# A change to a kernel

A Trainium2 kernel in raw Bass. Each change is traced through the code before it is run; then its result is given, and at the end why.

## The inputs

From the reference program:

~~~python
D_MODEL = 1024
BATCH = 1
SEQ = 256
DEPTH = 2
N_HEADS = 8
N_KV_HEADS = 2
HEAD_DIM = 128
Q_GROUP = N_HEADS // N_KV_HEADS
WINDOW = 128
BLOCK = 128
ROPE_THETA = 500000.0
ROPE_DIM = HEAD_DIM // 4
D_RNN = D_MODEL
N_RNN_BLOCKS = 4
RNN_BLOCK_W = D_RNN // N_RNN_BLOCKS
RNN_CONV_W = 4
RG_C = 8.0
D_FF = 3 * D_MODEL
FFN_CONV_W = 3
D_PLE = 256
LN_EPS = 1e-5
DN_ALPHA = (2 * DEPTH) ** 0.25
DN_BETA = (8 * DEPTH) ** -0.25
Q_WIDTH = N_HEADS * HEAD_DIM
KV_WIDTH = N_KV_HEADS * HEAD_DIM
IN_SIZES = (Q_WIDTH, KV_WIDTH, KV_WIDTH, D_RNN, D_RNN, D_MODEL, D_MODEL)
D_IN = sum(IN_SIZES)
kernel_name = "hybrid_swa_rglru_bidir_encoder"
_drawn_inputs = setup_inputs
def setup_inputs(seed: int = 0) -> dict:
    key = jax.random.key(seed)
    ks = jax.random.split(key, 32)
    f32 = jnp.float32
    L = DEPTH
    def nrm(k, shape, scale):
        return jax.random.normal(k, shape, f32) * scale
    rad = jax.random.uniform(ks[10], (L, 2, D_RNN), f32, 0.9, 0.999)
    return {
        "x": jax.random.normal(ks[0], (BATCH, SEQ, D_MODEL), f32),
        "p": jax.random.normal(ks[1], (DEPTH, BATCH, SEQ, D_PLE), f32),
        "ln_in_g": 1.0 + nrm(ks[2], (D_MODEL,), 0.02),
        "ln_in_b": nrm(ks[3], (D_MODEL,), 0.02),
        "w_in": nrm(ks[4], (L, D_MODEL, D_IN), D_MODEL ** -0.5),
        "attn_sink": nrm(ks[5], (L, N_HEADS), 0.5),
        "rnn_conv_w": nrm(ks[6], (L, 2, RNN_CONV_W, D_RNN), RNN_CONV_W ** -0.5),
        "rnn_conv_b": nrm(ks[7], (L, 2, D_RNN), 0.02),
        "rg_w_a": nrm(ks[8], (L, 2, N_RNN_BLOCKS, RNN_BLOCK_W, RNN_BLOCK_W), RNN_BLOCK_W ** -0.5),
        "rg_b_a": nrm(ks[9], (L, 2, D_RNN), 0.02),
        "rg_w_x": nrm(ks[11], (L, 2, N_RNN_BLOCKS, RNN_BLOCK_W, RNN_BLOCK_W), RNN_BLOCK_W ** -0.5),
        "rg_b_x": nrm(ks[12], (L, 2, D_RNN), 0.02),
        "rg_lambda": jnp.log(rad) - jnp.log1p(-rad),
        "w_proj_attn": nrm(ks[13], (L, Q_WIDTH, D_MODEL), Q_WIDTH ** -0.5),
        "w_proj_rnn": nrm(ks[14], (L, D_RNN, D_MODEL), D_RNN ** -0.5),
        "w_out": nrm(ks[15], (L, D_MODEL, D_MODEL), DN_BETA * D_MODEL ** -0.5),
        "ln1_g": 1.0 + nrm(ks[16], (L, D_MODEL), 0.02),
        "ln1_b": nrm(ks[17], (L, D_MODEL), 0.02),
        "w_up": nrm(ks[18], (L, D_MODEL, 2 * D_FF), D_MODEL ** -0.5),
        "ffn_conv_w": nrm(ks[19], (L, FFN_CONV_W, D_FF), FFN_CONV_W ** -0.5),
        "ffn_conv_b": nrm(ks[20], (L, D_FF), 0.02),
        "w_down": nrm(ks[21], (L, D_FF, D_MODEL), DN_BETA * D_FF ** -0.5),
        "w_ple": nrm(ks[22], (L, D_PLE, D_MODEL), DN_BETA * D_PLE ** -0.5),
        "w_ple_gate": nrm(ks[23], (L, D_MODEL, D_MODEL), D_MODEL ** -0.5),
        "ln2_g": 1.0 + nrm(ks[24], (L, D_MODEL), 0.02),
        "ln2_b": nrm(ks[25], (L, D_MODEL), 0.02),
    }
def setup_inputs(seed=0):
    import zlib
    import numpy as np
    out = dict(_drawn_inputs(seed))
    spreads = {}
    factors = {'ln_in_g': 2.684,
     'attn_sink': 64.0,
     'rnn_conv_b': 5.351,
     'rg_b_a': 41.678,
     'rg_b_x': 31.023,
     'ffn_conv_b': 8.0,
     'ln_in_b': 4.951}
    for name, (base, spread) in spreads.items():
        noise = np.random.default_rng([zlib.crc32(name.encode()), seed]).standard_normal(out[name].shape)
        drawn = base * np.exp(spread * noise) if base else spread * noise
        out[name] = __import__('jax').numpy.asarray(drawn.astype(out[name].dtype))
    for name, factor in factors.items():
        out[name] = (out[name] * factor).astype(out[name].dtype)
    return out
~~~

## The kernel

This version passes the check below. Parts that the changes do not touch are left out, as marked.

~~~python
from contextlib import ExitStack
import numpy as np
import concourse.bass as bass
from concourse import mybir
F32 = mybir.dt.float32
F32R = mybir.dt.float32r
I32 = mybir.dt.int32
ALU = mybir.AluOpType
ACT = mybir.ActivationFunctionType
AX_X = mybir.AxisListType.X
P = 128
DEPTH, SEQ, D = 2, 256, 1024
HEADS, KV_HEADS, HEAD_DIM = 8, 2, 128
GROUP = HEADS // KV_HEADS
# ... lines 15 to 20 left out
KT = D // P
# ... lines 22 to 28 left out
LN_EPS = 1e-5
# ... lines 30 to 39 left out
UNITS = {
# ... lines 41 to 71 left out
W_SLOTS = 5
STATE_HOME, RNN_HOME = W_SLOTS, W_SLOTS + 1
HOMES = W_SLOTS + 2
# ... lines 75 to 83 left out
    at = n - ITEM[l, "q0", 0]
# ... lines 85 to 91 left out
HOME, FORMER, LOADED = [], [], []
# ... lines 93 to 160 left out
QK_PAIRS = (4, 0, 1, 2, 3)
GROUPS = 2 * RNN_BLOCKS // 2
ROUNDS = KV_HEADS * TT
LAST_PIECES = ((0, 512), (512, 768), (768, 1024))
# ... lines 165 to 170 stand in the diff
    rope_step=6, qk_turned=5, qk_ready=5,
    scores=ROUNDS, soft_step=6 * ROUNDS, exp_done=5 * ROUNDS, probs=ROUNDS, probs_turned=ROUNDS,
    probs_back=ROUNDS, mixed=ROUNDS, attn_hi=ROUNDS, attn_ready=ROUNDS,
    param_step=16, param_exp=1, conv_base=8, conv_step=48, rin_hi=8, rin_ready=8,
    decay=16, pair_ready=8, m2_done=8, gated=8, root=GROUPS, rg_step=3 * GROUPS, scanned=GROUPS,
# ... lines 176 to 180 left out
def hybrid_encoder(nc, a, out):
    with ExitStack() as ctx:
        def sb(name, shape, dt=F32):
            return ctx.enter_context(nc.sbuf_tensor("sb_" + name, shape, dt))
        def sem(name):
            return ctx.enter_context(nc.semaphore(name))
# ... lines 187 to 192 left out
        w_lo, at = sb_at("w_lo", [P, W_SLOTS, 2048], F32R)
        raw = again("raw", [P, W_SLOTS, 2048], F32, at)
        x_both = sb("x_both", [P, KT, 2, SEQ], F32R)
        x_hi, x_lo = x_both[:, :, 0, :], x_both[:, :, 1, :]
        a_hi = sb("a_hi", [P, KT, SEQ], F32R)
        a_lo = sb("a_lo", [P, KT, SEQ], F32R)
        r_hi = sb("r_hi", [P, KT, SEQ], F32R)
        r_lo, at = sb_at("r_lo", [P, KT, SEQ], F32R)
        r_raw = again("r_raw", [P, KT * SEQ], F32, at)
        h = sb("h", [P, TT, D])
        lnp = sb("lnp", [P, 2, D])
        qk, at = sb_at("qk", [P, TT, QK_HEADS, HEAD_DIM])
        v_hi = again("v_hi", [P, TT, KV_HEADS, HEAD_DIM], F32R, at + 4 * KT * SEQ)
        v, at = sb_at("v", [P, TT, KV_HEADS, HEAD_DIM])
        v_lo = again("v_lo", [P, TT, KV_HEADS, HEAD_DIM], F32R, at)
        qkT, at = sb_at("qkT", [P, QK_HEADS, SEQ], F32R)
# ... lines 209 to 212 left out
        hb, at = sb_at("hb", [P, KT, SEQ])
# ... lines 214 to 217 left out
        soft = sb("soft", [P, GROUP, SEQ])
        pT, at = sb_at("pT", [P, TT, GROUP, P])
        p_hi = again("p_hi", [P, TT, GROUP, P], F32R, at)
        scan_in, at = sb_at("scan_in", [P, 2, 4, SEQ])
# ... lines 222 to 243 left out
        raw_at = [raw[:, i] for i in range(W_SLOTS)] + [whole(hb[:, :, :]), r_raw[:, :]]
        hi_at = [w_hi[:, i] for i in range(W_SLOTS)] + [scan_hi[:, :], whole(r_hi[:, :, :])]
        lo_at = [w_lo[:, i] for i in range(W_SLOTS)] + [hb_lo[:, :], whole(r_lo[:, :, :])]
        masks = sb("masks", [P, 2, P])
        ident = sb("ident", [P, P])
        st = sb("st", [P, TT, 4, 6])
        mv = sb("mv", [P, TT, 8])
# ... lines 251 to 253 left out
        s_raw = [sem(f"raw_loaded{i}") for i in range(HOMES)]
        s_emptied = [sem(f"bank_emptied{i}") for i in range(4)]
        s_split = sem("split")
        s_hi_part = sem("hi_part")
        s_products = sem("products")
        s_ln_step = sem("ln_step")
        s_ln_norm = sem("ln_norm")
        s_x_turned = sem("x_turned")
        s_x_hi = sem("x_hi")
# ... lines 263 to 289 left out
        s_root = sem("root")
# ... lines 291 to 306 left out
        s_f_ready = sem("f_ready")
        s_added = sem("added")
        s_ple_step = sem("ple_step")
# ... lines 310 to 315 stand in the diff
        s_small = sem("rnn_params_loaded")
        s_ffnp = sem("ffn_params_loaded")
        s_p = sem("p_loaded")
        s_const = sem("constants")
# ... lines 320 to 325 left out
        def value(name, l, count):
            return l * PER[name] + count + BASE.get(name, 0)
# ... lines 328 to 342 left out
        def first_norm_bank(row, c):
            return bank_of(0, f"q{c}", 1) if row else misc[:, 2 + c, :]
        def qk_lo_of(pair):
            first = 2 * pair
            if first < HEADS:
                return a_lo[:, first:first + 2, :]
# ... lines 349 to 355 stand in the diff
            def item_source(n):
                l, name, part = ITEMS[n]
                kind, src, first = UNITS[name]
# ... lines 359 to 369 left out
            def load_item(n):
                former = FORMER[n]
                if former == "state":
                    sp.wait_ge(s_rnn_ready, value("rnn_ready", ITEMS[n][0], 2))
                elif former == "rnn":
                    sp.wait_ge(s_products, PRODUCT[ITEMS[n][0], "pr1", 1])
                elif former is not None:
                    sp.wait_ge(s_products, last_product(former))
                home = HOME[n]
                parts = item_source(n)
                step = item_size(n) // len(parts)
                for i, src in enumerate(parts):
                    dst = raw_at[home][:, i * step:(i + 1) * step].rearrange("p (k n) -> p k n", k=src.shape[1])
                    sp.dma_start(dst, src).then_inc(s_raw[home], 16)
            def load_norm(l, n):
                if n == 0:
                    sp.wait_ge(s_ln_norm, value("ln_norm", l, 0))
# ... lines 387 to 401 stand in the diff
                for n in range(head + 1, head + 3):
                    load_item(n)
                sp.wait_ge(s_rnn_ready, value("rnn_ready", l, 0))
                sp.dma_start(rnnp[:], a["rnnp"][bass.ds(l, 1)].rearrange("a p d k c -> p (a d) k c")
                             ).then_inc(s_small, 16)
                sp.dma_start(sink[:], a["attn_sink"][bass.ds(l, 1)].to_broadcast((P, HEADS))).then_inc(s_small, 16)
                for n in range(head + 3, ITEM[l, "gr0", 0]):
                    load_item(n)
                sp.wait_ge(s_f_ready, value("f_ready", l, 0))
                sp.dma_start(ffnp[:], a["ffnp"][bass.ds(l, 1)].rearrange("a p k c -> p (a k) c")
# ... lines 412 to 415 left out
                sp.dma_start(p_in, a["p"][bass.ds(l, 1), 0].rearrange("a (t q) c -> q (a t) c", q=P)
# ... lines 417 to 419 left out
            sp.wait_ge(s_ln_norm, value("ln_norm", DEPTH, 0))
            sp.dma_start(lnp[:], a["ln"][2 * DEPTH:2 * DEPTH + 1].to_broadcast((P, 2, D))).then_inc(s_lnp, 16)
            for t in range(TT):
                for i, (begin, end) in enumerate(LAST_PIECES):
                    sp.wait_ge(s_last_ready, len(LAST_PIECES) * t + i + 1)
                    sp.dma_start(out[0, t * P:(t + 1) * P, begin:end], h[:, t, begin:end]).then_inc(s_out, 16)
# ... lines 426 to 435 stand in the diff
                                    base=0, pattern=[[-1, P]], channel_multiplier=1).then_inc(s_const, 1)
            nc.gpsimd.affine_select(out=masks[:, 1, :], in_=masks[:, 1, :], compare_op=ALU.is_ge, fill=MASKED,
                                    base=0, pattern=[[1, P]], channel_multiplier=-1).then_inc(s_const, 1)
        @block.tensor
        def _(pe):
# ... lines 441 to 444 left out
            def weights(l, name, part):
                n = ITEM[l, name, part]
                pe.wait_ge(s_split, n + 1)
                return hi_at[HOME[n]], lo_at[HOME[n]]
            def token_part(l, name, hh, t, left):
# ... lines 450 to 452 left out
                for k in range(4):
                    kk = 4 * hh + k
                    cols = slice(512 * k, 512 * k + 512)
# ... lines 456 to 569 left out
                            pe.wait_ge(s_f_ready, value("f_ready", l, 2 * LAST + 2))
                        down_part(l, LAST, 1, t, [c]).then_inc(s_products, 1)
                        if (t, c) == (1, 0) and l + 1 < DEPTH:
                            turn_h(l + 1, 0, 0, [1])
# ... lines 574 to 581 stand in the diff
                if first:
                    pe.wait_ge(s_emptied[RING[l, name, t][0]], free(l, name, t))
                if x is x_hi:
                    pe.wait_ge(s_x_hi, value("x_hi", l, ready))
                else:
                    x_ready(l, ready)
# ... lines 588 to 596 stand in the diff
                    last = nc.tensor.matmul(bank_of(l, name, t), x_hi[:, 4 * hh + k, t * P:(t + 1) * P],
# ... lines 598 to 618 stand in the diff
                    high_passes(l, "q1", 1, t, 2 + 2 * t)
                for name in ("q0", "q1"):
                    low_pass(l, name, 0, 0)
                    low_pass(l, name, 0, 1).then_inc(s_products, 1)
                    low_pass(l, name, 1, 0).then_inc(s_products, 1)
                    low_pass(l, name, 1, 1).then_inc(s_products, 1)
            def query_units(l):
                x = (x_hi, x_lo)
                x_ready(l, 1)
                token_part(l, "q0", 0, 0, x)
                x_ready(l, 2)
                token_part(l, "q0", 1, 0, x).then_inc(s_products, 1)
                turn_h(l, 0, 1, [0])
                token_part(l, "q1", 0, 0, x)
                turn_h(l, 0, 1, [1])
                x_ready(l, 3)
                token_part(l, "q0", 0, 1, x).then_inc(s_products, 1)
                x_ready(l, 4)
                token_part(l, "q0", 1, 1, x).then_inc(s_products, 1)
                token_part(l, "q1", 0, 1, x).then_inc(s_products, 1)
                for t in range(TT):
                    token_part(l, "q1", 1, t, x).then_inc(s_products, 1)
# ... lines 641 to 646 left out
            def turn_h(l, norm, t, halves=(0, 1)):
                for c in halves:
                    pe.wait_ge(s_ln_norm, value("ln_norm", l, 2 * (TT * norm + t) + c + 1))
# ... lines 650 to 663 left out
            def scores(l, r):
# ... lines 665 to 672 left out
                for i in range(GROUP):
                    head = GROUP * g + i
                    last = three(misc[:, i // 2, SEQ * (i % 2):SEQ * (i % 2 + 1)],
                                 [x[:, head, b * P:(b + 1) * P] for x in (qkT, a_lo)], keys, True, True)
                last.then_inc(s_scores, 1)
            def turn_probs(l, r):
# ... lines 679 to 683 left out
                for kb in range(TT):
                    for i in range(GROUP):
                        last = turn(misc[:, 2 + kb, i * P:(i + 1) * P], soft[:, i, kb * P:(kb + 1) * P])
                last.then_inc(s_probs_turned, 1)
            def mix_values(l, r):
                pe.wait_ge(s_v_ready, value("v_ready", l, 1))
                pe.wait_ge(s_probs_lo, value("probs_lo", l, r + 1))
                for kb in range(TT):
                    last = three(misc[:, 2, :], [x[:, kb, r // TT, :] for x in (v_hi, v_lo)],
# ... lines 693 to 700 stand in the diff
                rnn = (r_hi, r_lo)
                if l == 0:
                    first_query_units(l)
# ... lines 704 to 706 left out
                for i, name in enumerate(WITH_BLOCK):
                    half = feature_half if UNITS[name][0] == "feature" else mixer_token_half
                    half(l, name, 0)
# ... lines 710 to 714 left out
                    half(l, name, 1)
# ... lines 716 to 775 left out
                last_down_units(l)
        @block.scalar
        def _(act):
# ... lines 779 to 790 stand in the diff
                    split[0] += 1
            def x_parts(l, count, banks, scale):
                for i, (t, c) in enumerate(banks):
                    act.wait_ge(s_x_turned, value("x_turned", l, count + i + 1))
                    nc.scalar.activation(x_hi[:, 4 * c:4 * c + 4, t * P:(t + 1) * P], misc[:, 2 * t + c, :].rearrange("p (k t) -> p k t", k=4), ACT.Copy,
                                         scale=scale).then_inc(s_x_hi, 1)
# ... lines 797 to 852 left out
            def root(l, g):
                act.wait_ge(s_m2_done, value("m2_done", l, 2 * g + 2))
                nc.scalar.activation(root_m[:, :, :], root_m[:, :, :], ACT.Sqrt, scale=0.25).then_inc(s_root, 1)
# ... lines 856 to 875 left out
            def take_second(l, j, unit, hh):
# ... lines 877 to 883 left out
                nc.scalar.copy(half_of(name)[:, hh], ring[:, pair:pair + 2, SEQ:2 * SEQ]).then_inc(s_taken, 1)
# ... lines 885 to 912 left out
            def unit_out(l, name):
                for t in range(TT):
                    if name in ("q0", "q1"):
                        i = int(name[1])
                        out_of(l, name, t, qk[:, t, 4 * i:4 * i + 4, :].rearrange("p h d -> p (h d)"), ACT.Copy)
                    elif name == "kv":
                        act.wait_ge(s_products, PRODUCT[l, "kv", t])
                        nc.scalar.copy(qk[:, t, HEADS:QK_HEADS, :].rearrange("p h d -> p (h d)"),
                                       bank_of(l, "kv", t)[:, 0:KV_WIDTH])
                        nc.scalar.copy(v[:, t].rearrange("p h d -> p (h d)"),
# ... lines 923 to 929 left out
                out_of(l, f"xr{unit}", hh, xT[:, at:at + 2, :].rearrange("p k s -> p (k s)"), ACT.Copy)
            def yr_out(l, unit, hh, func):
                at = 4 * unit + 2 * hh
# ... lines 933 to 950 stand in the diff
                    act.dma_start(rope[:], a["rope"]).then_inc(s_rope, 16)
                split_to(l, "q0", 1)
                unit_out(l, "q0")
                split_to(l, "q1", 0)
                act.wait_ge(s_param_step, value("param_step", l, 1))
                nc.scalar.activation(lam_t[:, 1], lam_t[:, 0], ACT.Exp).then_inc(s_param_exp, 1)
                split_to(l, "q1", 1)
                unit_out(l, "q1")
# ... lines 959 to 1063 left out
                if l + 1 < DEPTH:
                    split_to(l + 1, "q1", 0, 0)
            for t in range(TT):
                act.wait_ge(s_last_step, LAST_STEPS * t + 8)
                nc.scalar.activation(mv[:, t, 2:3], mv[:, t, 2:3], ACT.Sqrt).then_inc(s_last_root, 1)
        @block.vector
        def _(dve):
            def split_lo(n):
                home, size = HOME[n], item_size(n)
                dve.wait_ge(s_hi_part, n + 1)
                nc.vector.tensor_tensor(lo_at[home][:, 0:size], raw_at[home][:, 0:size],
                                        hi_at[home][:, 0:size].bitcast(F32), ALU.subtract).then_inc(s_split, 1)
            split = [0]
            def split_to(l, name, part, ahead=AHEAD):
                while split[0] <= min(ITEM[l, name, part] + ahead, len(ITEMS) - 1):
                    split_lo(split[0])
                    split[0] += 1
            def norm_step(l, n, t, k):
                dve.wait_ge(s_ln_step, value("ln_step", l, STATS_DONE[n][t] + k))
            def norm_stats(l, n, t, c):
                nc.vector.bn_stats(st[:, t, c, :], h[:, t, 512 * c:512 * c + 512]).then_inc(s_ln_step, 1)
# ... lines 1085 to 1090 stand in the diff
                nc.vector.bn_aggr(mv[:, t, 0:2], st[:, t, 0:2]).then_inc(s_ln_step, 1)
                norm_step(l, n, t, 1)
                mean, var = mv[:, t, 0:1], mv[:, t, 1:2]
                var_eps, nhalf, y, u = (mv[:, t, i:i + 1] for i in range(2, 6))
                nc.vector.tensor_scalar(var_eps, var, LN_EPS, None, ALU.add).then_inc(s_ln_step, 1)
                nc.vector.tensor_scalar(nhalf, var, LN_EPS, -0.5, ALU.add, ALU.mult).then_inc(s_ln_step, 1)
                norm_step(l, n, t, 2)
                nc.vector.tensor_scalar(y.bitcast(I32), var_eps.bitcast(I32), -0.5, RSQRT_MAGIC,
                                        ALU.mult, ALU.add).then_inc(s_ln_step, 1)
                for i in range(3):
                    norm_step(l, n, t, 4 + 2 * i)
                    nc.vector.scalar_tensor_tensor(out=u, in0=y, scalar=y, in1=nhalf, op0=ALU.mult,
                                                   op1=ALU.mult).then_inc(s_ln_step, 1)
                    norm_step(l, n, t, 5 + 2 * i)
                    nc.vector.scalar_tensor_tensor(out=y, in0=u, scalar=1.5, in1=y, op0=ALU.add,
                                                   op1=ALU.mult).then_inc(s_ln_step, 1)
            def norm_apply(l, n, t):
                mean, y = mv[:, t, 0:1], mv[:, t, 4:5]
# ... lines 1109 to 1126 stand in the diff
                        dve.wait_ge(s_ple_step, value("ple_step", l, 0))
                    dve.wait_ge(s_products, PRODUCT[l - 1, f"d{LAST}", (t, c)])
                    at = h[:, t, 512 * c:512 * c + 512]
                    nc.vector.tensor_tensor(at, at, misc[:, 2 * t + c, :], ALU.add).then_inc(s_added, 1)
                    dve.wait_ge(s_added, value("added", l - 1, 2 * t + c + 1))
                norm_stats(l, 0, t, c)
            def last_norm(t):
                def step(k):
                    dve.wait_ge(s_last_step, LAST_STEPS * t + k)
                if t == 0:
                    dve.wait_ge(s_ple_step, value("ple_step", DEPTH, 0))
                if t == 1:
                    dve.wait_ge(s_products, PRODUCT[DEPTH - 1, f"d{LAST - 1}", 1])
                    at = h[:, 1, 512:1024]
                    nc.vector.tensor_tensor(at, at, misc[:, 3, :], ALU.add).then_inc(s_last_columns, 1)
                for i, (begin, end) in enumerate(LAST_PIECES):
# ... lines 1143 to 1151 left out
                    nc.vector.tensor_tensor(at, at, bank, ALU.add).then_inc(s_last_step, 1)
                    step(2 * i + 1)
                    nc.vector.bn_stats(st[:, t, i, :], at).then_inc(s_last_step, 1)
                step(2 * len(LAST_PIECES))
                nc.vector.bn_aggr(mv[:, t, 0:2], st[:, t, 0:len(LAST_PIECES)]).then_inc(s_last_step, 1)
                step(7)
                mean, var = mv[:, t, 0:1], mv[:, t, 1:2]
                root, nhalf, y, u = (mv[:, t, i:i + 1] for i in range(2, 6))
                nc.vector.tensor_scalar(root, var, LN_EPS, None, ALU.add).then_inc(s_last_step, 1)
                nc.vector.tensor_scalar(nhalf, var, LN_EPS, -0.5, ALU.add, ALU.mult).then_inc(s_last_step, 1)
                dve.wait_ge(s_lnp, 32 * DEPTH)
                def centred(c):
                    at = slice(512 * c, 512 * c + 512)
                    nc.vector.scalar_tensor_tensor(out=h[:, t, at], in0=h[:, t, at], scalar=mean, in1=lnp[:, 0, at],
                                                   op0=ALU.subtract, op1=ALU.mult).then_inc(s_last_step, 1)
                centred(0)
                dve.wait_ge(s_last_root, t + 1)
                nc.vector.reciprocal(y, root).then_inc(s_last_step, 1)
# ... lines 1170 to 1177 left out
                for begin, end in LAST_PIECES:
                    nc.vector.scalar_tensor_tensor(out=h[:, t, begin:end], in0=h[:, t, begin:end], scalar=y,
                                                   in1=lnp[:, 1, begin:end], op0=ALU.mult,
                                                   op1=ALU.add).then_inc(s_last_ready, 1)
            def x_parts(l, count, banks, scale):
                for i, (t, c) in enumerate(banks):
                    dve.wait_ge(s_x_hi, value("x_hi", l, count + i + 1))
                    nc.vector.scalar_tensor_tensor(
                        out=x_lo[:, 4 * c:4 * c + 4, t * P:(t + 1) * P],
                        in0=misc[:, 2 * t + c, :].rearrange("p (k t) -> p k t", k=4), scalar=scale,
                        in1=x_hi[:, 4 * c:4 * c + 4, t * P:(t + 1) * P].bitcast(F32),
                        op0=ALU.mult, op1=ALU.subtract).then_inc(s_x_ready, 1)
            def params(l):
# ... lines 1191 to 1200 left out
                nc.vector.tensor_scalar(z2, e, 2.0, None, ALU.add).then_inc(s_param_step, 1)
                dve.wait_ge(s_param_step, value("param_step", l, 3))
                nc.vector.reciprocal(z2, z2).then_inc(s_param_step, 1)
# ... lines 1204 to 1217 left out
                nc.vector.scalar_tensor_tensor(out=coef[:, 1], in0=poly, scalar=-8.0, in1=low, op0=ALU.mult,
                                               op1=ALU.add).then_inc(s_param_step, 1)
                dve.wait_ge(s_param_step, value("param_step", l, 15))
                nc.vector.tensor_scalar(coef[:, 0], coef[:, 1], -1.0, None, ALU.mult).then_inc(s_param_step, 1)
            def rotate(l):
# ... lines 1223 to 1229 left out
                nc.vector.tensor_tensor(x1, rope_t[0][:, 0], rope_t[0][:, 1], ALU.subtract).then_inc(s_rope_step, 1)
                nc.vector.tensor_tensor(x2, rope_t[1][:, 0], rope_t[1][:, 1], ALU.add).then_inc(s_rope_step, 1)
            def qk_lo(l, steps):
                for i in steps:
                    dve.wait_ge(s_qk_ready, value("qk_ready", l, i + 1))
                    pair = QK_PAIRS[i]
                    nc.vector.tensor_tensor(qk_lo_of(pair), misc[:, min(i, 3), :].rearrange("p (h s) -> p h s", h=2),
                                            qkT[:, 2 * pair:2 * pair + 2, :].bitcast(F32),
                                            ALU.subtract).then_inc(s_qk_lo_ready, 1)
            def softmax_max(l, r):
# ... lines 1240 to 1244 left out
                nc.vector.tensor_tensor(other, other, mask, ALU.add).then_inc(s_soft_step, 1)
# ... lines 1246 to 1264 left out
            def v_low(l):
                dve.wait_ge(s_v_hi, value("v_hi", l, 1))
                nc.vector.tensor_tensor(v_lo[:, :, :, :].rearrange("p t h d -> p (t h d)"),
                                        v[:, :, :, :].rearrange("p t h d -> p (t h d)"),
                                        v_hi[:, :, :, :].rearrange("p t h d -> p (t h d)").bitcast(F32),
                                        ALU.subtract).then_inc(s_v_ready, 1)
            def probs_low(l, r):
# ... lines 1272 to 1274 left out
                nc.vector.tensor_tensor(p_lo[:, :, :, :].rearrange("p a g t -> p (a g t)"),
                                        misc[:, 2:4, :].rearrange("p a n -> p (a n)"),
                                        p_hi[:, :, :, :].rearrange("p a g t -> p (a g t)").bitcast(F32),
                                        ALU.subtract).then_inc(s_probs_lo, 1)
            def attn_out(l, r):
# ... lines 1280 to 1282 left out
                nc.vector.tensor_tensor(a_lo[at], misc[:, 2, :].rearrange("p (i t) -> p i t", i=GROUP), a_hi[at].bitcast(F32),
                                        ALU.subtract).then_inc(s_attn_ready, 1)
            def conv(l, i):
                direction, b = divmod(i, RNN_BLOCKS)
                dve.wait_ge(s_conv_base, value("conv_base", l, i + 1))
                for k in range(1, CONV_W):
                    for j in range(2):
# ... lines 1290 to 1294 left out
                        nc.vector.scalar_tensor_tensor(
                            out=xc[:, i % 2, j, to], in0=xT[:, ft, frm], scalar=rnnp[:, direction, ft, k:k + 1],
                            in1=xc[:, i % 2, j, to], op0=ALU.mult, op1=ALU.add).then_inc(s_conv_step, 1)
            def conv_lo(l, i):
                b = i % RNN_BLOCKS
                dve.wait_ge(s_rin_hi, value("rin_hi", l, i + 1))
                nc.vector.tensor_tensor(r_lo[:, 2 * b:2 * b + 2, :], xc[:, i % 2], r_hi[:, 2 * b:2 * b + 2, :].bitcast(F32),
                                        ALU.subtract).then_inc(s_rin_ready, 1)
            def gate_input(l, i):
# ... lines 1304 to 1307 left out
                nc.vector.scalar_tensor_tensor(out=state[:, 2 * b:2 * b + 2, :], in0=tx[:, i % 2], scalar=1.0,
                                               in1=xc[:, i % 2], op0=ALU.add, op1=ALU.mult).then_inc(s_gated, 1)
# ... lines 1310 to 1314 left out
            def scan(l, g):
# ... lines 1316 to 1318 left out
                dve.wait_ge(s_root, value("root", l, g + 1))
# ... lines 1320 to 1328 left out
                nc.vector.tensor_tensor_scan(flat, decays, flat, 0.0, ALU.mult, ALU.add).then_inc(s_scanned, 1)
            def rnn_out(l, c):
                at = slice(4 * c, 4 * c + 4)
                dve.wait_ge(s_scanned, value("scanned", l, 3 + c))
                nc.vector.tensor_tensor(hf[:, at, :], hf[:, at, :], hb[:, at, :], ALU.add).then_inc(s_rnn_step, 1)
# ... lines 1334 to 1339 left out
            def rnn_lo(l, c):
                at = slice(4 * c, 4 * c + 4)
                dve.wait_ge(s_rnn_hi, value("rnn_hi", l, c + 1))
                nc.vector.tensor_tensor(r_lo[:, at, :], hf[:, at, :], r_hi[:, at, :].bitcast(F32),
                                        ALU.subtract).then_inc(s_rnn_ready, 1)
# ... lines 1345 to 1350 left out
            def merge_second(l, j, unit, hh):
# ... lines 1352 to 1354 left out
                for d in range(2):
                    key = (l, name, (hh, d))
                    nc.vector.tensor_tensor(both[:, d, :], both[:, d, :], bank_of(*key)[:, 0:SEQ], ALU.add).then_inc(
# ... lines 1358 to 1362 left out
            def outer_taps(l, j, hh):
# ... lines 1364 to 1366 left out
                for d in range(2):
                    ft = 4 * j + 2 * hh + d
                    nc.vector.scalar_tensor_tensor(
                        out=c[:, d, 1:SEQ], in0=gate[:, d, 0:SEQ - 1], scalar=ffnp[:, ft, 0:1],
                        in1=c[:, d, 1:SEQ], op0=ALU.mult, op1=ALU.add).then_inc(s_tap_step, 1)
                for d in range(2):
                    ft = 4 * j + 2 * hh + d
                    dve.wait_ge(s_tap_step, value("tap_step", l, 6 * j + 3 * hh + d + 1))
                    last = nc.vector.scalar_tensor_tensor(
                        out=c[:, d, 0:SEQ - 1], in0=gate[:, d, 1:SEQ], scalar=ffnp[:, ft, 2:3],
                        in1=c[:, d, 0:SEQ - 1], op0=ALU.mult, op1=ALU.add)
# ... lines 1378 to 1383 left out
            def hidden_lo(l, j, hh):
                dve.wait_ge(s_f_hi, value("f_hi", l, 2 * j + hh + 1))
                at = slice(4 * (j % 2) + 2 * hh, 4 * (j % 2) + 2 * hh + 2)
                nc.vector.tensor_tensor(a_lo[:, at, :], tmp[:, hh + 2 * (j % 2)], a_hi[:, at, :].bitcast(F32),
                                        ALU.subtract).then_inc(s_f_ready, 1)
            def out_proj(l, c, t):
# ... lines 1390 to 1392 left out
                nc.vector.scalar_tensor_tensor(out=at, in0=at, scalar=ALPHA, in1=bank_of(*key), op0=ALU.mult,
                                               op1=ALU.add).then_inc(s_emptied[RING[key][0]], 1)
            for begin, count in ((s_ln_norm, 1), (s_rnn_ready, 1), (s_f_ready, 1),
                                 (s_gated, 1), (s_m2_done, 1), (s_scanned, 1), *((s, 1) for s in s_emptied)):
# ... lines 1397 to 1413 stand in the diff
                    add_ffn(l, 1, 1)
                    norm_rest(l, 0, 1)
                x_parts(l, 2, [(1, 0), (1, 1)], 1.0)
                split_to(l, "q0", 1)
                params(l)
                split_to(l, "q1", 0)
                split_to(l, "q1", 1)
# ... lines 1421 to 1472 left out
                for c in range(2):
# ... lines 1474 to 1479 left out
                    for t in range(TT):
                        at = (slice(None), t, slice(512 * c, 512 * c + 512))
                        nc.vector.tensor_tensor(ga[at], ga[at], gr[at], ALU.add).then_inc(s_merge, 1)
# ... lines 1483 to 1486 left out
                nc.vector.tensor_tensor(whole(a_lo[:, 0:2, :]), misc[:, 1, :], whole(a_hi[:, 0:2, :]).bitcast(F32),
                                        ALU.subtract).then_inc(s_p_ready, 1)
# ... lines 1489 to 1510 left out
                for j in range(FF_GROUPS):
# ... lines 1512 to 1526 left out
                    if j == 1:
# ... lines 1528 to 1530 left out
                        nc.vector.scalar_tensor_tensor(out=flat, in0=gr.rearrange("p t n -> p (t n)"), scalar=1.0,
                                                       in1=flat, op0=ALU.add, op1=ALU.mult).then_inc(s_ple_step, 1)
                    if j == 2:
# ... lines 1534 to 1536 left out
                        nc.vector.scalar_tensor_tensor(out=h_flat, in0=h_flat, scalar=ALPHA, in1=flat, op0=ALU.mult,
                                                       op1=ALU.add).then_inc(s_ple_step, 1)
# ... lines 1539 to 1577 left out
~~~

## The check

Each version is built for the chip and then run in the instruction-level simulator with its race detector on. The run must end, and the outputs must be finite and agree with the reference within bounds. A version can fail by a data race, a semaphore race, a deadlock, NaN or inf, wrong values, a read of memory that it has not written, or a refusal by the build. The simulator fills memory that was never written with NaN and refuses most reads of bytes that still belong to an earlier tile.

## Change 1, to the kernel above

~~~diff
--- before.py
+++ after.py
@@ -165,6 +165,7 @@
 LAST_STEPS = 14
 LN_REST = 12
 LN_STEPS = 2 + LN_REST
+FIRST_MISSING = LN_STEPS - 10
 STATS_DONE = ((2, LN_STEPS + 2), (2 * LN_STEPS + 2, 3 * LN_STEPS + 2))
 PER = dict(
     qk_lo_ready=5, probs_lo=ROUNDS, v_ready=1, v_hi=1, ln_step=2 * TT * LN_STEPS, ln_norm=4 * TT, x_turned=3 * 4, x_hi=3 * 4, x_ready=3 * 4,
@@ -310,6 +311,11 @@
         s_h = [sem(f"h_loaded{t}") for t in range(TT)]
         s_lnp = sem("lnp_loaded")
         s_ln_row = sem("first_ln_row_loaded")
+        s_ln_hi = sem("first_ln_rows_hi")
+        s_ln_lo = sem("first_ln_rows_lo")
+        s_pick = sem("first_ln_row_picks")
+        s_first_root = sem("first_norm_root")
+        s_h_first = sem("h_loaded_first_half")
         s_ln_spread = sem("first_ln_spread")
         s_raw_first = sem("first_raw_half_loaded")
         s_hi_first = sem("first_hi_half")
@@ -349,7 +355,11 @@
             return a_hi[:, 0:HEADS, :].rearrange("p (g i) s -> p g i s", g=KV_HEADS)[:, :, 0, :]
         def wide_half(j, name, hh):
             return 4 * j + 2 * "gv".index(name[0]) + hh + 1
-        ones = soft[0:1, 0, 0:P]
+        ln_rows = lnp[0:4, 0, 0:512]
+        ln_hi = a_hi[0:4, 0:2, :].rearrange("p k s -> p (k s)")
+        ln_lo = a_lo[0:4, 0:2, :].rearrange("p k s -> p (k s)")
+        pick = a_hi[0:4, 2:4, :].rearrange("p k s -> p (k s)")
+        pick_f32 = soft[0:4, 0:2, :].rearrange("p g s -> p (g s)")
         block = ctx.enter_context(nc.Block())
         @block.sync
         def _(sp):
@@ -387,15 +397,15 @@
                 else:
                     sp.wait_ge(s_rnn_ready, value("rnn_ready", l, 2))
                 sp.dma_start(lnp[:], a["ln"][bass.ds(2 * l + n, 1)].to_broadcast((P, 2, D))).then_inc(s_lnp, 16)
-            sp.dma_start(h[:, 0, :], a["x"][0, 0:P, :]).then_inc(s_h[0], 16)
+            sp.dma_start(h[:, 0, 0:512], a["x"][0, 0:P, 0:512]).then_inc(s_h_first, 16)
+            sp.dma_start(h[:, 0, 512:D], a["x"][0, 0:P, 512:D]).then_inc(s_h[0], 16)
             for l in range(DEPTH):
                 head = ITEM[l, "q0", 0]
                 if l == 0:
                     for i, signal in enumerate((s_raw_first, s_raw[HOME[0]])):
                         dst = raw_at[HOME[0]][:, 1024 * i:1024 * i + 1024].rearrange("p (k n) -> p k n", k=2)
                         sp.dma_start(dst, item_source(0)[0][:, 2 * i:2 * i + 2]).then_inc(signal, 16)
-                        if i == 0:
-                            sp.dma_start(h[:, 1, :], a["x"][0, P:SEQ, :]).then_inc(s_h[1], 16)
+                    sp.dma_start(h[:, 1, :], a["x"][0, P:SEQ, :]).then_inc(s_h[1], 16)
                 else:
                     load_item(head)
                     load_norm(l, 0)
@@ -426,10 +436,12 @@
             sp.wait_ge(s_out, 16 * TT * len(LAST_PIECES))
         @block.gpsimd
         def _(pool):
-            nc.gpsimd.memset(ones, 1.0).then_inc(s_const, 1)
+            nc.gpsimd.memset(pick_f32, 0.0).then_inc(s_const, 1)
             nc.gpsimd.memset(ident[:], 0.0).then_inc(s_const, 1)
             nc.gpsimd.memset(masks[:], 0.0).then_inc(s_const, 1)
             pool.wait_ge(s_const, 3)
+            nc.gpsimd.affine_select(out=pick_f32, in_=pick_f32, compare_op=ALU.not_equal, fill=1.0, base=0,
+                                    pattern=[[-1, 4], [0, P]], channel_multiplier=1).then_inc(s_const, 1)
             nc.gpsimd.affine_select(out=ident[:], in_=ident[:], compare_op=ALU.not_equal, fill=1.0, base=0,
                                     pattern=[[-1, P]], channel_multiplier=1).then_inc(s_const, 1)
             nc.gpsimd.affine_select(out=masks[:, 0, :], in_=masks[:, 0, :], compare_op=ALU.is_ge, fill=MASKED,
@@ -574,8 +586,8 @@
             def high_pass(l, name, hh, t, ready, x, ks=range(4)):
                 n = ITEM[l, name, hh]
                 hi = hi_at[HOME[n]]
-                if n == 0 and ks[-1] < 2:
-                    pe.wait_ge(s_hi_first, 1)
+                if l == 0 and n < 3 and ks[-1] < 2:
+                    pe.wait_ge(s_hi_first, n + 1)
                 else:
                     pe.wait_ge(s_hi_part, n + 1)
                 first = hh == 0 and x is x_hi and ks[0] == 0
@@ -588,9 +600,9 @@
                 for k in ks:
                     nc.tensor.matmul(bank_of(l, name, t), x[:, 4 * hh + k, t * P:(t + 1) * P],
                                      hi[:, 512 * k:512 * k + 512], start=first and k == ks[0], stop=False)
-            def high_passes(l, name, hh, t, ready):
-                high_pass(l, name, hh, t, ready, x_hi)
-                high_pass(l, name, hh, t, ready, x_lo)
+            def high_passes(l, name, hh, t, ready, ks=range(4)):
+                high_pass(l, name, hh, t, ready, x_hi, ks)
+                high_pass(l, name, hh, t, ready, x_lo, ks)
             def low_pass(l, name, hh, t):
                 hi, lo = weights(l, name, hh)
                 for k in range(4):
@@ -598,21 +610,31 @@
                                             lo[:, 512 * k:512 * k + 512], start=False, stop=hh == 1 and k == 3)
                 return last
             def spread_first_norm():
-                pe.wait_ge(s_ln_row, 16)
+                pe.wait_ge(s_pick, 1)
+                pe.wait_ge(s_ln_hi, 1)
                 for c in range(2):
                     for row in range(2):
-                        nc.tensor.matmul(first_norm_bank(row, c), ones, lnp[0:1, row, 512 * c:512 * c + 512],
-                                         start=True, stop=True).then_inc(s_ln_spread, 1)
+                        i = 2 * row + c
+                        nc.tensor.matmul(first_norm_bank(row, c), pick[:, P * i:P * i + P], ln_hi,
+                                         start=True, stop=False)
+                    if c == 0:
+                        pe.wait_ge(s_ln_lo, 1)
+                    for row in range(2):
+                        i = 2 * row + c
+                        nc.tensor.matmul(first_norm_bank(row, c), pick[:, P * i:P * i + P], ln_lo,
+                                         start=False, stop=True).then_inc(s_ln_spread, 1)
             def first_query_units(l):
                 turn_h(l, 0, 0)
                 high_pass(l, "q0", 0, 0, 1, x_hi, range(0, 2))
                 high_pass(l, "q0", 0, 0, 1, x_hi, range(2, 4))
                 high_pass(l, "q0", 0, 0, 1, x_lo)
-                high_passes(l, "q0", 1, 0, 2)
+                high_passes(l, "q0", 1, 0, 2, range(0, 2))
+                high_passes(l, "q0", 1, 0, 2, range(2, 4))
                 turn_h(l, 0, 1, [0])
-                high_passes(l, "q1", 0, 0, 1)
+                high_passes(l, "q1", 0, 0, 1, range(0, 2))
                 turn_h(l, 0, 1, [1])
                 high_passes(l, "q0", 0, 1, 3)
+                high_passes(l, "q1", 0, 0, 1, range(2, 4))
                 high_passes(l, "q1", 0, 1, 3)
                 high_passes(l, "q0", 1, 1, 4)
                 for t in range(TT):
@@ -693,8 +715,8 @@
                                  [p_hi[:, kb, :, :], p_lo[:, kb, :, :]], kb == 0, kb == TT - 1)
                 last.then_inc(s_mixed, 1)
             pe.sem_inc(s_p_turned, BASE["p_turned"])
-            pe.wait_ge(s_const, 6)
             spread_first_norm()
+            pe.wait_ge(s_const, 7)
             for l in range(DEPTH):
                 x = (x_hi, x_lo)
                 attn = (a_hi, a_lo)
@@ -779,12 +801,22 @@
             def split_hi(n):
                 home, size = HOME[n], item_size(n)
                 act.wait_ge(s_raw[home], LOADED[n])
-                at = slice(1024 if n == 0 else 0, size)
-                nc.scalar.copy(hi_at[home][:, at], raw_at[home][:, at]).then_inc(s_hi_part, 1)
-            def split_first_half():
-                act.wait_ge(s_raw_first, 16)
-                nc.scalar.copy(hi_at[HOME[0]][:, 0:1024], raw_at[HOME[0]][:, 0:1024]).then_inc(s_hi_first, 1)
+                nc.scalar.copy(hi_at[home][:, 0:size], raw_at[home][:, 0:size]).then_inc(s_hi_part, 1)
             split = [0]
+            def split_half(half):
+                n = split[0]
+                home = HOME[n]
+                at = slice(1024 * half, 1024 * half + 1024)
+                if n == 0 and half == 0:
+                    act.wait_ge(s_raw_first, 16)
+                else:
+                    act.wait_ge(s_raw[home], LOADED[n])
+                signal = s_hi_part if half else s_hi_first
+                nc.scalar.copy(hi_at[home][:, at], raw_at[home][:, at]).then_inc(signal, 1)
+                split[0] += half
+            def split_in_halves():
+                split_half(0)
+                split_half(1)
             def split_to(l, name, part, ahead=AHEAD):
                 while split[0] <= min(ITEM[l, name, part] + ahead, len(ITEMS) - 1):
                     split_hi(split[0])
@@ -933,18 +965,26 @@
                 out_of(l, f"yr{unit}", hh, yg[:, at:at + 2, :].rearrange("p k s -> p (k s)"), func)
             def pg_out(l, c, t):
                 out_of(l, f"pg{c}", t, gr[:, t, 512 * c:512 * c + 512], ACT.Tanh, 0.5)
-            act.dma_start(lnp[0:1], a["ln"][0:1]).then_inc(s_ln_row, 16)
+            act.dma_start(ln_rows, a["ln"][0].rearrange("i (c n) -> (i c) n", c=2)).then_inc(s_ln_row, 16)
+            act.wait_ge(s_const, 3)
+            nc.scalar.activation(mv[:, 1, 7:8], masks[:, 0, 0:1], ACT.Sqrt)
+            act.wait_ge(s_const, 4)
+            nc.scalar.copy(pick, pick_f32).then_inc(s_pick, 1)
+            act.wait_ge(s_ln_row, 16)
+            nc.scalar.copy(ln_hi, ln_rows).then_inc(s_ln_hi, 1)
+            act.wait_ge(s_ln_step, value("ln_step", 0, 4))
+            nc.scalar.activation(mv[:, 0, 2:3], mv[:, 0, 2:3], ACT.Sqrt).then_inc(s_first_root, 1)
             for l in range(DEPTH):
                 if l == 0:
-                    split_first_half()
-                    split_to(l, "q0", 0, 0)
+                    split_in_halves()
                 x_parts(l, 0, [(0, 0)], 1.0)
-                if l == 0:
-                    split_to(l, "q0", 1, 0)
                 x_parts(l, 1, [(0, 1)], 1.0)
                 if l == 0:
-                    split_to(l, "q1", 0, 0)
+                    split_in_halves()
+                    split_half(0)
                 x_parts(l, 2, [(1, 0)], 1.0)
+                if l == 0:
+                    split_half(1)
                 x_parts(l, 3, [(1, 1)], 1.0)
                 if l == 0:
                     split_to(l, "q1", 1, 0)
@@ -1085,6 +1125,43 @@
             def norm_rest(l, n, t):
                 norm_root(l, n, t)
                 norm_apply(l, n, t)
+            def first_rows_low():
+                dve.wait_ge(s_ln_hi, 1)
+                nc.vector.tensor_tensor(ln_lo, ln_rows, ln_hi.bitcast(F32), ALU.subtract).then_inc(s_ln_lo, 1)
+            def first_norm():
+                def step(k):
+                    dve.wait_ge(s_ln_step, value("ln_step", 0, k))
+                step(2)
+                nc.vector.memset(mv[:, 0, 6:7], 0.0)
+                nc.vector.bn_aggr(mv[:, 0, 0:2], st[:, 0, 0:2]).then_inc(s_ln_step, 1)
+                step(3)
+                mean, var = mv[:, 0, 0:1], mv[:, 0, 1:2]
+                root, nhalf, y, u = (mv[:, 0, i:i + 1] for i in range(2, 6))
+                nc.vector.tensor_scalar(root, var, LN_EPS, None, ALU.add).then_inc(s_ln_step, 1)
+                nc.vector.tensor_scalar(nhalf, var, LN_EPS, -0.5, ALU.add, ALU.mult).then_inc(s_ln_step, 1)
+                def centred(c):
+                    at = slice(512 * c, 512 * c + 512)
+                    dve.wait_ge(s_ln_spread, 2 * c + 1)
+                    nc.vector.scalar_tensor_tensor(out=h[:, 0, at], in0=h[:, 0, at], scalar=mean,
+                                                   in1=first_norm_bank(0, c), op0=ALU.subtract,
+                                                   op1=ALU.mult).then_inc(s_ln_step, 1)
+                centred(0)
+                dve.wait_ge(s_first_root, 1)
+                nc.vector.reciprocal(y, root).then_inc(s_ln_step, 1)
+                centred(1)
+                step(7)
+                nc.vector.scalar_tensor_tensor(out=u, in0=y, scalar=y, in1=nhalf, op0=ALU.mult,
+                                               op1=ALU.mult).then_inc(s_ln_step, 1)
+                step(9)
+                nc.vector.scalar_tensor_tensor(out=y, in0=u, scalar=1.5, in1=y, op0=ALU.add,
+                                               op1=ALU.mult).then_inc(s_ln_step, FIRST_MISSING + 1)
+                step(LN_STEPS)
+                for c in range(2):
+                    at = slice(512 * c, 512 * c + 512)
+                    dve.wait_ge(s_ln_spread, 2 * c + 2)
+                    nc.vector.scalar_tensor_tensor(out=h[:, 0, at], in0=h[:, 0, at], scalar=y,
+                                                   in1=first_norm_bank(1, c), op0=ALU.mult,
+                                                   op1=ALU.add).then_inc(s_ln_norm, 1)
             def norm_root(l, n, t):
                 norm_step(l, n, t, 0)
                 nc.vector.memset(mv[:, t, 6:7], 0.0)
@@ -1109,18 +1186,22 @@
                 for c in range(2):
                     at = slice(512 * c, 512 * c + 512)
                     if (l, n) == (0, 0):
-                        dve.wait_ge(s_ln_spread, 2 * c + 2)
+                        dve.wait_ge(s_ln_spread, 2 * c + 1)
                         gain, offset = first_norm_bank(0, c), first_norm_bank(1, c)
                     else:
                         dve.wait_ge(s_lnp, 32 * l + 16 * n)
                         gain, offset = lnp[:, 0, at], lnp[:, 1, at]
                     nc.vector.scalar_tensor_tensor(out=h[:, t, at], in0=h[:, t, at], scalar=mean, in1=gain,
                                                    op0=ALU.subtract, op1=ALU.mult).then_inc(s_ln_step, 1)
+                    if (l, n) == (0, 0):
+                        dve.wait_ge(s_ln_spread, 2 * c + 2)
                     norm_step(l, n, t, 11 + c)
                     nc.vector.scalar_tensor_tensor(out=h[:, t, at], in0=h[:, t, at], scalar=y, in1=offset,
                                                    op0=ALU.mult, op1=ALU.add).then_inc(s_ln_norm, 1)
             def add_ffn(l, t, c):
-                if c == 0:
+                if l == 0 and t == 0:
+                    dve.wait_ge(s_h[0] if c else s_h_first, 16)
+                elif c == 0:
                     dve.wait_ge(s_h[t], 16)
                 if l:
                     if (t, c) == (0, 0):
@@ -1397,17 +1478,20 @@
                 dve.sem_inc(begin, count)
             dve.sem_inc(s_ple_step, 1)
             for l in range(DEPTH):
+                if l == 0:
+                    first_rows_low()
                 add_ffn(l, 0, 0)
                 add_ffn(l, 0, 1)
-                norm_rest(l, 0, 0)
                 if l == 0:
+                    first_norm()
                     add_ffn(l, 1, 0)
+                    x_parts(l, 0, [(0, 0)], 1.0)
                     add_ffn(l, 1, 1)
-                    x_parts(l, 0, [(0, 0)], 1.0)
                     norm_root(l, 0, 1)
                     x_parts(l, 1, [(0, 1)], 1.0)
                     norm_apply(l, 0, 1)
                 else:
+                    norm_rest(l, 0, 0)
                     x_parts(l, 0, [(0, 0)], 1.0)
                     add_ffn(l, 1, 0)
                     x_parts(l, 1, [(0, 1)], 1.0)
~~~

### Trace

1. The hunks in order.
 - FIRST_MISSING = LN_STEPS - 10 = 4.
 - Five new semaphores: s_ln_hi, s_ln_lo, s_pick, s_first_root, s_h_first.
 - `ones` is replaced by views: ln_rows in lnp[0:4], ln_hi and pick in a_hi[0:4], ln_lo in a_lo[0:4], pick_f32 in soft[0:4].
 - SP: h[:, 0] is loaded in two column halves; the load of h[:, 1] moves later.
 - Pool: the memset goes to pick_f32, and one more affine_select raises s_const to 7.
 - PE: `high_pass` waits s_hi_first for n < 3; `high_passes` takes ks; the spread becomes hi/lo matmuls with K = 4; the first passes are reordered; the s_const wait is 7 and comes after the spread.
 - ACT: split halves; a 4-row load; a Sqrt on masks into mv[:, 1, 7:8]; copies to pick and ln_hi; a root on mv[:, 0, 2:3].
 - DVE: first_rows_low, first_norm, a split spread wait, separate h waits, and a new start order.

2. Does s_ln_step still total 14 for the first tile? Two bn_stats give 2, bn_aggr 3, root 4, nhalf 5, centred(0) 6, reciprocal 7, centred(1) 8, u 9. The last y adds FIRST_MISSING + 1 = 5, giving 14. The stats of t = 1 then give 15 and 16, matching STATS_DONE[0][1] = LN_STEPS + 2 = 16. The total closes.

3. Are the small operands of first_norm ordered? step(3) covers mean and var. ACT waits for 4, which the root write supplies, and replaces mv[:, 0, 2:3]. DVE reads it only after s_first_root. step(7) covers reciprocal and nhalf, step(9) covers u, and step(14) covers y and both centred writes. The Trainium skill's VectorE page warns that program order alone does not make a same-engine read-after-write safe; each such pair here has its semaphore wait.

4. Is h present when read? add_ffn(0, 0, 0) waits s_h_first for columns 0 to 511, and c = 1 waits s_h[0] for 512 to 1023. t = 1 waits s_h[1] at c = 0. Each DMA has its own semaphore, reaching 16.

5. Do the four rows land right? `(i c) n` puts gain halves in rows 0 and 1 and offset halves in rows 2 and 3. The matmul uses i = 2 * row + c. The select pattern `[[-1, 4], [0, P]]` with channel multiplier 1 gives p - i, so fill 1.0 lands where p = i, in a block of 128 columns. pick is 4 by 512, ln_hi 4 by 512, and the output is one bank. ACT writes pick after s_const 4, and PE reads it after s_pick. ln_hi precedes s_ln_hi; ln_lo is written by DVE before s_ln_lo. All operand bytes have writers.

6. Is PSUM safe in the spread? For c = 0 the banks are misc 2 and the q0 t = 1 bank; each gets start=True once and then the low part with start=False. Increments run row 0 → 1, row 1 → 2, then 3 and 4 for c = 1. DVE reads gain after 2c + 1 and offset after 2c + 2, when that bank is complete. misc 2 is rewritten only by turn_h(l, 0, 1, [0]), which waits for the third ln_norm; misc 3 and the q1 t = 1 bank follow the fourth. No reader is overtaken.

7. Can the new splits deadlock? With q0,0; q0,1; q1,0 as items 0, 1, 2, ACT raises s_hi_first to 1, then 2, then 3, and s_hi_part likewise. Item 2's second half follows x_parts(l, 2). That needs turn_h(1, [0]), which PE issues before q1's first half. PE asks for q1 range(2, 4) only after q0,0,1, so x_parts 2 is not held behind it. split_half(0) leaves split[0] alone and split_half(1) adds 1. The accumulation start stays on q1's first range, as `first` needs ks[0] == 0. There is no cycle.

8. Can the startup handshake block? DVE needs s_ln_hi, which ACT gives after s_const 4 and s_ln_row. ACT then needs ln_step 4, which DVE reaches from h loads once it has s_ln_hi. DVE's centred(0) needs PE, which needs s_pick and s_ln_hi. ACT raises these before its ln_step wait. This closes.

9. Who else touches masks when the new ACT Sqrt reads it? ACT runs `act.wait_ge(s_const, 3)` and then `nc.scalar.activation(mv[:, 1, 7:8], masks[:, 0, 0:1], ACT.Sqrt)`. Three memsets supply 3, so the bytes are initialised. Pool has also waited for 3 and runs its selects on its own: pick_f32 (4), ident (5), then `affine_select(out=masks[:, 0, :], in_=masks[:, 0, :], ...)` (6). That output includes column 0, four bytes in each partition, exactly what ACT reads.

10. Does anything order those two? Pool has no wait after `pool.wait_ge(s_const, 3)`, and the Sqrt increments nothing. ACT's next wait is s_const 4, after the Sqrt; value 4 comes from the pick select and does not hold Pool back. The ordering would have to run from ACT's read to Pool's write, and no semaphore goes that way. For the reverse order ACT would need s_const 6. The engines run independently, so the read and write are unordered. Pool's two earlier selects may delay the write, but ACT may also be delayed by its queue and the table load, which the ScalarE page puts at about 1.3 µs plus a drain.

11. Does equal data cure it? For column 0 the condition is p - 0 >= 0, true everywhere, so the select writes back 0.0 and the Sqrt gives 0. Values stay finite. The write still covers the bytes, and a check of ordering does not depend on their value.

12. Does mv[:, 1, 7:8] clash? DVE uses columns 0 to 5 and memsets 6 in that row; column 7 is disjoint. The later uses of soft, a_hi and a_lo follow PE work that comes after the spread. The s_const users in omitted lines cannot be checked.

13. Forecast: counts, values and progress hold. The remaining fault is ACT's read of masks[:, 0, 0:1] against Pool's in-place select. It is unordered on every schedule and is met at startup. A data race report is expected; the residual doubt is whether the detector lets the read pass.

Verdict before the run: it fails with a data race (chance of passing: 18 in 100).

### Result

The version failed with a data race.

~~~text
RaceCondition: Single-core race (core 0)
WRITE(sb_masks) without proper synchronization with prior op READ(sb_masks) which is Activation instruction #2, but this WRITE is only synchronized with Activation instructions through #0.
Prior Instruction I-6253 : ACT Activation wait:S[constants]>=3 out=[dt.float32@sb_mv_set+15:[[16, 128], [1, 1]]] in=[dt.float32@sb_masks_set:[[256, 128], [1, 1]], 0, 1, 0] func=ActivationFunctionType.Sqrt 
Current Instruction I-454 :  PL TensorScalarAffineSelect out=[dt.float32@sb_masks_set:[[256, 128], [1, 128]]] in=[R[Pool_val_-246811958_455], dt.float32@sb_masks_set:[[256, 128], [1, 128]]] base=0 pattern=[[-1, 128]] channel_multiplier=1 compare_op=AluOpType.is_ge fill_value=nan  update:S[constants]++1
~~~

## Trying a fix

Steps 9 and 10 found this fault. READ(sb_masks) is ACT's Sqrt after constants>=3; the WRITE is Pool's `is_ge` select with pattern [[-1, 128]]. One repair is an initialised input that Pool does not rewrite after the read. `pick_f32`, final at count 4, serves; a wait for 7 would hold back `pick`.

~~~diff
--- before.py
+++ after.py
@@ -967,7 +967,6 @@
                 out_of(l, f"pg{c}", t, gr[:, t, 512 * c:512 * c + 512], ACT.Tanh, 0.5)
             act.dma_start(ln_rows, a["ln"][0].rearrange("i (c n) -> (i c) n", c=2)).then_inc(s_ln_row, 16)
-            act.wait_ge(s_const, 3)
-            nc.scalar.activation(mv[:, 1, 7:8], masks[:, 0, 0:1], ACT.Sqrt)
             act.wait_ge(s_const, 4)
+            nc.scalar.activation(mv[0:4, 1, 7:8], pick_f32[:, 0:1], ACT.Sqrt)
             nc.scalar.copy(pick, pick_f32).then_inc(s_pick, 1)
             act.wait_ge(s_ln_row, 16)
~~~

Count 4 orders the last Pool write of `pick_f32` before the Sqrt, and the following copy already reads those bytes and signals `s_pick`, so later writers of `soft` gain no new ordering need. The input is 1 or 0 on four partitions, so the root is finite. ACT no longer touches `masks`. No semaphore count or space total changes. The residual risk is a second fault hidden behind this early report, perhaps in a left-out line. Chance of passing: 84 in 100.

The patched version passed the check.

The run confirms that reading `pick_f32` after count 4 removes the race, and the check found no second fault behind it; the patched version was not run on a chip. The patch cures the fault without touching a check. It gives up the Sqrt's overlap with Pool's first select and narrows the discarded output to `mv[0:4, 1, 7:8]`.

## Why change 1 failed

The deciding rule is the message's: a write must be synchronised with an earlier read by another engine. The count of 3 orders the memsets before the Sqrt, but gives no order from the Sqrt to Pool's later select.

In the passing kernel the same select stood, but no printed ACT instruction read `masks` before it.

By the code a chip would not be harmed: column 0 keeps 0.0, and no printed line reads column 7 of `mv`.

The trace in hindsight. The trace's forecast was right. Steps 9 and 10 decided it, and both hold. Step 11 is right that equal data does not excuse the pair. Step 6 says too much with "only": `turn_probs` and `mix_values` also write `misc` 2, but later in the layer, so its point about the first rewrite stands.

The result settles step 13's doubt whether the detector lets the read pass. The patched version keeps the norm, spread and split code, and the check found no fault in it. Step 12 rested partly on left-out lines for `soft`, `a_hi`, `a_lo` and the `s_const` users; the pass showed no fault there. The trace named no second fault.

To carry over. When an instruction is added, even a dummy or warm-up one, that reads bytes which another engine writes, check that semaphores order the read and each such write, one way or the other, even if the result is thrown away and the bytes keep their value.
